# A change to a kernel

A Trainium2 kernel in raw Bass. Each change is traced through the code before it is run; then its result is given, and at the end why.

## The inputs

From the reference program:

~~~python
D_MODEL = 1024
BATCH = 1
SEQ = 256
DEPTH = 2
GRID_W = 64
CTX_LEN = 256
EPS = 1e-6
POOL_WINDOWS = (2, 4, 8, 16)
POOL_GROUPS = 4
POOL_GROUP_DIM = D_MODEL // 16
POOL_WIDTH = POOL_GROUPS * POOL_GROUP_DIM
SGU_CHUNK = 128
SGU_HEADS = 4
SGU_HEAD_DIM = D_MODEL // 16
SGU_WIDTH = SGU_HEADS * SGU_HEAD_DIM
NA_HEAD_DIM = 64
NA_HEADS = D_MODEL // 128
NA_WIDTH = NA_HEADS * NA_HEAD_DIM
NA_KH = 8
NA_KW = 16
ROPE_THETA = 10000.0
N_BRANCH = 3
D_FF = 4 * D_MODEL
P_END = POOL_WIDTH
U_END = P_END + SGU_WIDTH
VS_END = U_END + SGU_WIDTH
Q_END = VS_END + NA_WIDTH
K_END = Q_END + NA_WIDTH
V_END = K_END + NA_WIDTH
PROJ_COLS = V_END + N_BRANCH * D_MODEL
SPLIT_POINTS = (P_END, U_END, VS_END, Q_END, K_END, V_END)
N_MIXERS = 3
D_FF_2 = 4 * D_MODEL
NORM_EPS = 1e-6
ROPE_BASE = 10000.0
A_HEADS = 8
A_DQK = D_MODEL // (2 * A_HEADS)
A_DV = D_MODEL // A_HEADS
A_CHUNK = 128
A_IN = 2 * A_HEADS * A_DQK + A_HEADS * A_DV + D_MODEL + 4 * A_HEADS
SWA_HEADS = 16
def setup_inputs(seed=0):
    out = dict(first_inputs(seed))
    for name, value in second_inputs(seed + 1).items():
        if name != "x":
            out[name + "_2"] = value
    return out
def setup_inputs(seed=0):
    import zlib
    import numpy as np
    out = dict(_drawn_inputs(seed))
    spreads = {}
    factors = {'na_rpb': 7.042,
     'norm_mix_2': 6.592,
     'norm_ffn_2': 4.599,
     'mlstm_head_norm_2': 8.0,
     'swa_sink_2': 8.0,
     'final_norm_2': 2.797}
    for name, (base, spread) in spreads.items():
        noise = np.random.default_rng([zlib.crc32(name.encode()), seed]).standard_normal(out[name].shape)
        drawn = base * np.exp(spread * noise) if base else spread * noise
        out[name] = jnp.asarray(drawn.astype(out[name].dtype))
    for name, factor in factors.items():
        out[name] = (out[name] * factor).astype(out[name].dtype)
    return out
~~~

## The kernel

This version passes the check below. Parts that the changes do not touch are left out, as marked.

~~~python
from contextlib import ExitStack
import numpy as np
import concourse.bass as bass
from concourse import mybir
F32 = mybir.dt.float32
F32R = mybir.dt.float32r
ALU = mybir.AluOpType
ACT = mybir.ActivationFunctionType
AX_X = mybir.AxisListType.X
P = 128
D = 1024
KC = D // P
LAT = 256
CTX = 256
ALL = LAT + CTX
# ... lines 16 to 19 left out
HD = 64
QSCALE = HD ** -0.5
RPB_H, RPB_W = 15, 31
LN_EXP = "natural_log_exp_and_others"
# ... lines 24 to 29 stand in the diff
V_COND = 0
V_BMOD = V_COND + 2 * KC * 2
V_N1 = V_BMOD + 4 * 48
# ... lines 33 to 36 left out
V_GB = V_HN + MH
# ... lines 38 to 43 left out
def make_plan():
    phases = []
    hunits = []
    bank_of, nth = [], []
# ... lines 48 to 57 left out
    def phase(kind, tiles=(), units=0, mods=(), per=1, twice=(), at=None, splits=0, extra=None, banks=(0, 1, 2, 3), halves=(), spread=False, **kw):
        ph = dict(kind=kind, norm=n["norm"], head=n["head"], x=n["x"], s=n["s"], u=n["u"], mu=n["mu"], **kw)
        mods = list(mods)
        steps, rest = [], None
        for i, e in enumerate(tiles):
            st = dict(i=i, s=n["s"] if e is not None else None, u=n["u"], units=e or 0, mods=[], modu=None, modkey=None, parts=[], late=False,
                      half=i in halves, extra=(extra or {}).get(i, ()))
            n["s"] += e is not None
            add_units((e or 0) + len(st["extra"]), banks)
            if at is None or i in at:
                count = 2 if i in twice else per
                st["mods"], mods = mods[:count], mods[count:]
            st["parts"] = [(key, range(2 if spread else 4)) for key in st["mods"]]
            if rest is not None:
                st["parts"].append((rest, range(2, 4)))
            rest = st["mods"][-1] if spread and st["mods"] else None
            full = [key for key, ks in st["parts"] if key[2] and ks[-1] == 3]
            assert len(full) < 2 or kind == "mod0"
            if full:
                st["modu"], st["modkey"] = n["mu"], full[0]
                n["mu"] += 1
            steps.append(st)
        assert not mods and rest is None
        add_units(units, banks)
        n["x"] += splits
        ph.update(steps=steps, end=n["u"])
        if kind == "to_h":
# ... lines 85 to 90 stand in the diff
            n["sq"] += ph["squares"] != "first"
            n["sq7"] += ph["squares"] != "first"
        phases.append(ph)
        return ph
    def blocks(layer, first, last):
        return [(layer, b, half) for b in range(first, last) for half in range(2)]
# ... lines 97 to 101 left out
    for layer in range(4):
        block, l = layer // 2, layer % 2
        cols = ALL if l == 0 else LAT
        nt = cols // P
        base = dict(layer=layer, block=block, l=l, cols=cols)
# ... lines 107 to 109 left out
        n["norm"] += 1
        if block == 0:
            phase("b1_in", tiles=(nt, 2, nt, 2, 2, 2, 2, 4, 4), extra=small,
                  mods=blocks(0, 4, 8) if l == 0 else (), at=range(1, 9), **base)
            if layer == 1:
                phase("load_ctx", block=1)
# ... lines 116 to 125 stand in the diff
            phase("to_h", tiles=(2,) * 4, src="m", gate=2, name="m_out", **base)
        else:
            turns = lambda *cs: tuple(("rope", c) for c in cs)
            phase("s_in", tiles=(2, 2, 2, 4, 2), extra={2: turns(0, 1), 3: turns(8, 9), 4: turns(2, 3)}, **base)
            phase("s_heads", tiles=(2,), extra={0: turns(4, 5, 6, 7)}, banks=(0,), **base)
            n["head"] += 8
            k = n["turn"] % 4
# ... lines 133 to 150 stand in the diff
def build(nc, io):
    plan, bank_of, nth = make_plan()
    ctx = ExitStack()
    with ctx:
        def sb(name, shape, dtype=F32):
            return ctx.enter_context(nc.sbuf_tensor(name, shape, dtype))
        def sem(name):
            return ctx.enter_context(nc.semaphore(name))
        ring = sb("ring", [P, SLOTS, TILE])
# ... lines 160 to 174 stand in the diff
        ident_r = x0_l[:, 2, LAT:LAT + P]
        work = sb("work", [P, 6, 1024])
        scr = work[:, 1:3, :].rearrange("p b (q n) -> p b q n", q=2)
        pt = work[:, 0:4:3, :].rearrange("p b (q k n) -> p b q k n", q=2, k=4)
        aux = sb("aux", [P, A_SIZE])
        ident = sb("ident", [P, P])
        unit = sb("unit", [P, 5])
        final_w = sb("final_w", [P, KC])
        mean_d = unit[:, 1:2].broadcast_to([P, P])
# ... lines 184 to 186 left out
        mod = sb("mod", [P, 2, 48, 2])
        gain = sb("gain", [P, 2, 2, KC, 2])
# ... lines 189 to 206 left out
        PS = ctx.enter_context(nc.psum_tensor("PS", [P, 8, 512], F32))
# ... lines 208 to 213 left out
        gate = big[:, 12:16, :]
# ... lines 215 to 239 left out
        ssum = pt[:, 0, 0, :, :].rearrange("p b n -> p (b n)")
        nrm = scr[:, 1, :, :]
        weighted = (sqb[:, 0, 0:LAT], sqb[:, 1, 0:LAT], nrm[:, 1, 0:LAT])
        rs = pt[:, 1, 0, :, :].rearrange("p b n -> p (b n)")
# ... lines 244 to 249 left out
        s_mcol = sem("mod_columns_ready")
# ... lines 251 to 265 left out
        s_unit = sem("unit_done")
        s_free = [sem(f"bank_evacuated_{i}") for i in range(4)]
        s_silu = sem("silu_ready")
        s_silu_a = sem("silu_sigmoid")
        s_sq = sem("square_sum_ready")
        s_sqm = sem("mean_square_done")
        s_rstd = sem("inverse_deviation_ready")
        s_sq7 = sem("last_square_ready")
# ... lines 274 to 278 left out
        s_fsum = sem("final_squares_summed")
        s_fmean = sem("final_mean_square_done")
# ... lines 281 to 286 stand in the diff
        s_ff = sem("hidden_ready")
        s_bias = sem("bias_ready")
# ... lines 289 to 336 left out
        def view8(t):
            return t.rearrange("p (k n) -> p k n", k=8)
# ... lines 339 to 350 left out
        for ph in plan:
# ... lines 352 to 407 left out
        tiles, split_raw, mod_raw = [], {}, {}
# ... lines 409 to 420 left out
                    what, count = "mod", 1 + sum(x[0] == "mod" for x in tiles)
# ... lines 422 to 433 left out
        for ph in plan:
# ... lines 435 to 447 left out
        for ph in plan:
# ... lines 449 to 472 left out
        for ph in plan:
# ... lines 474 to 487 left out
        def wait_units(eng, n):
            for b in range(4):
                done = bank_of[:n].count(b)
                if done > 0:
                    eng.wait_ge(s_free[b], done)
        def wait_unit(eng, u):
            eng.wait_ge(s_free[bank_of[u]], nth[u] + 1)
        def norm_item(ph, j):
            parts = segs(ph["width"])
# ... lines 497 to 502 stand in the diff
            return sq_[:, c, :] if c < 8 else sk[:, c - 8, 0:LAT]
        def unit_parts(ph, i):
# ... lines 505 to 507 left out
            return pair, slice(c0 + P * qt, c0 + P * qt + P), slice(c0, ALL), tiles
# ... lines 509 to 533 left out
        mod_unit_of = {st["modkey"][:2]: st["modu"] for ph in plan for st in ph["steps"] if st["modkey"]}
        summed = {}
        for ph in plan:
# ... lines 537 to 540 left out
        before = None
        for ph in plan:
# ... lines 543 to 644 left out
        def _(pe):
            pe.wait_ge(s_vec, 48)
            def tile(st):
                pe.wait_ge(s_wl, 2 * st["s"] + 1)
                return w_h[:, st["s"] % 2, :], w_l[:, st["s"] % 2, :]
            def second_half(st):
                pe.wait_ge(s_wl, 2 * st["s"] + 2)
            def bank(u):
                if nth[u] > 0:
                    pe.wait_ge(s_free[bank_of[u]], nth[u])
                return PS[:, bank_of[u], :]
            def product(out, stat, mov, start, stop):
                kw = dict(skip_group_check=True)
                nc.tensor.matmul(out, stat[0], mov[0], start=start, stop=False, **kw)
                nc.tensor.matmul(out, stat[0], mov[1], start=False, stop=False, **kw)
                return nc.tensor.matmul(out, stat[1], mov[0], start=False, stop=stop, **kw)
# ... lines 661 to 670 left out
            def tokm(st, u, w, tt):
# ... lines 672 to 677 left out
                mm.then_inc(s_unit, 1)
            def both_parts(form, st, w, j, k):
                n = form.get("n", 256)
                if form["stays"]:
                    stat = [form.get("view", view8)(x)[:, k, P * j:P * j + P] for x in w]
                    mov = [x[:, k, 0:n] for x in (a_h, a_l)]
                    return (stat[0], mov[0]), (stat[1], mov[0]), (stat[0], mov[1])
                stat = [x[:, k, P * j:P * j + P] for x in (a_h, a_l)]
                mov = [view8(x)[:, k, :] for x in w]
                return (stat[0], mov[0]), (stat[0], mov[1]), (stat[1], mov[0])
            def first_tiles(need, *tiles):
                ws = [tile(st) for st, _ in tiles]
                outs = [[bank(st["u"] + j)[:, 0:form.get("n", 256)] for j in range(st["units"])] for st, form in tiles]
                def chunk(i, k):
                    st, form = tiles[i]
                    kw = dict(skip_group_check=True)
                    pe.wait_ge(s_xh, need + k + 1)
                    if k == KC // 2:
                        second_half(st)
                    for j in range(st["units"]):
                        a, b, _ = both_parts(form, st, ws[i], j, k)
                        nc.tensor.matmul(outs[i][j], a[0], a[1], start=(k == 0), stop=False, **kw)
                        nc.tensor.matmul(outs[i][j], b[0], b[1], start=False, stop=False, **kw)
                    pe.wait_ge(s_xl, need + k + 1)
                    for j in range(st["units"]):
                        c = both_parts(form, st, ws[i], j, k)[2]
                        mm = nc.tensor.matmul(outs[i][j], c[0], c[1], start=False, stop=(k == KC - 1), **kw)
                        if k == KC - 1:
                            mm.then_inc(s_unit, 1)
                joint = range(KC // 2) if len(tiles) == 2 else ()
                for k in joint:
                    for i in range(2):
                        chunk(i, k)
                for i, (st, _) in enumerate(tiles):
# ... lines 712 to 717 stand in the diff
            def row_products(st):
                for key in st["mods"]:
                    w, b, half = view4(raw_slot(pe, mod_raw[key])), key[1], key[2]
# ... lines 721 to 732 left out
            def first_squares():
# ... lines 734 to 737 left out
                mm.then_inc(s_sqm, 1)
            def mod_unit(st, columns=None):
                if st["modu"] is None or by_dots(st["modkey"]):
                    return
                key = st["modkey"]
                pe.wait_ge(s_mtile, mod_count[key])
                if st["modu"]:
                    pe.wait_ge(s_mcol, columns or st["modu"])
                for s in range(mod_vectors(st["modkey"])):
                    for c in range(4):
                        mm = nc.tensor.transpose(PS[:, 6 + s, P * c:P * c + P], acc_of(key)[:, s, P * c:P * c + P], ident[:, :])
                mm.then_inc(s_mcsum, 1)
# ... lines 750 to 759 left out
                tiles = s_in["steps"] if c not in (6, 7) else ph["steps"]
# ... lines 761 to 765 left out
            def small_unit(ph, u, what, i):
# ... lines 767 to 770 left out
                elif what == "pool":
# ... lines 772 to 779 left out
                    mm.then_inc(s_unit, 1)
                elif what == "wp":
                    wait_unit(pe, ph["steps"][4]["u"] + 2 + i)
                    wp = aux[:, A_WP + P * i:A_WP + P * i + P]
                    nc.tensor.matmul(bank(u)[:, 0:cols], wp, pooled[:, i, 0:cols],
                                     start=True, stop=True).then_inc(s_unit, 1)
                else:
# ... lines 787 to 801 left out
                    mm.then_inc(s_unit, 1)
            for ph in plan:
                kind, u = ph["kind"], ph["u"]
                cols = ph.get("cols")
                if kind == "mod0":
# ... lines 807 to 814 left out
                    mod_unit(b3, columns=1)
                    nc.tensor.transpose(PS[0:32, 5, 0:P], silu[:, :, :, :].rearrange("p b k v -> p (b k v)"), ident[:, :]
                                        ).then_inc(s_srow, 1)
# ... lines 818 to 824 stand in the diff
                            pe.wait_ge(s_sqctx, 1)
                            nc.tensor.matmul(PS[:, 5, 0:CTX], mean_d, ssum[:, LAT:ALL], start=True, stop=True
                                             ).then_inc(s_sqmc, 1)
                            w = LAT
                        pe.wait_ge(s_sq, ph["sq"] + 1)
                        nc.tensor.matmul(PS[:, 4, 0:w], mean_d, ssum[:, 0:w], start=True, stop=False)
                        pe.wait_ge(s_sq7, ph["sq7"] + 1)
                        nc.tensor.matmul(PS[:, 4, 0:w], mean_d, nrm[:, 0, 0:w], start=False, stop=True
                                         ).then_inc(s_sqm, 1)
# ... lines 834 to 838 left out
                elif kind == "b1_in":
                    steps = ph["steps"]
                    tok, chans = dict(stays=False), dict(stays=True, n=cols)
# ... lines 842 to 845 left out
                    for i, st in list(enumerate(steps))[1 + ph["l"]:]:
# ... lines 847 to 857 left out
                        for e, (what, j) in enumerate(st["extra"]):
                            small_unit(ph, u + st["units"] + e, what, j)
                        mod_unit(st)
# ... lines 861 to 867 stand in the diff
                            fm(st, st["u"] + c, w, slice(P * c, P * c + P), from_a, cols)
                        mod_unit(st)
                elif kind in ("mix", "post"):
# ... lines 871 to 1196 left out
        def _(act):
            act.wait_ge(s_vec, 48)
            steps = [0]
            def step(ins):
                steps[0] += 1
                ins.then_inc(s_act, 1)
                act.wait_ge(s_act, steps[0])
            def copy_unit(u, out, src_cols, func=ACT.Copy, m=P, **kw):
                act.wait_ge(s_unit, u + 1)
                nc.scalar.activation(out, PS[0:m, bank_of[u], src_cols], func, **kw).then_inc(s_free[bank_of[u]], 1)
# ... lines 1207 to 1210 left out
            def round_w(n):
                if n >= NSPLIT or n < rounded[0]:
                    return
                rounded[0] = n + 1
                raw = raw_slot(act, split_raw[n])
                if n >= 2:
                    act.wait_ge(*release[n - 2])
                for c in split_cols(n):
                    nc.scalar.activation(w_h[:, n % 2, c], raw[:, c], ACT.Copy).then_inc(s_wh, 1)
            def round_half(n, i):
                rounded[0] = n + i
                raw = raw_slot(act, split_raw[n])
                act.wait_ge(*release[n - 2])
                c = split_cols(n)[i]
                nc.scalar.activation(w_h[:, n % 2, c], raw[:, c], ACT.Copy).then_inc(s_wh, 1)
# ... lines 1226 to 1230 left out
            def round_hidden(ph, g):
# ... lines 1232 to 1237 left out
                nc.scalar.activation(hidden_pair(g)[0][:, :, 0:cols],
                                     hid[:, 4 * (g % 8):4 * (g % 8) + 4, 0:cols], ACT.Copy).then_inc(s_xh, 1)
            def rounded_norm(ph, j):
                k, parts = norm_item(ph, j)
                act.wait_ge(s_nrm, ph["nrm"] + j + 1)
                for s, c in parts:
# ... lines 1244 to 1249 stand in the diff
            for b in range(2):
                c0 = V_COND + b * 2 * KC
# ... lines 1252 to 1254 left out
            for ph in plan:
                kind, u = ph["kind"], ph["u"]
                cols = ph.get("cols")
                if kind == "mod0":
                    def copy_rows(i):
                        act.wait_ge(s_mtpe, 2 * i + 2)
                        nc.scalar.activation(mod_rows[:, i, :], PS[0:2, i, :], ACT.Copy).then_inc(s_mrow, 1)
# ... lines 1262 to 1264 left out
                    act.wait_ge(s_sqm, 1)
                    inverse_root(rs[:, 0:ALL], PS[:, 4, 0:ALL]).then_inc(s_rstd, 1)
# ... lines 1267 to 1269 left out
                elif kind == "norm":
                    n0 = ph["norm"]
                    w = ph["width"]
                    first = ph["squares"] == "first"
# ... lines 1274 to 1281 left out
                    if ph["squares"] == "joined":
                        act.wait_ge(s_sqmc, 1)
                        inverse_root(rs[:, LAT:ALL], PS[:, 5, 0:CTX]).then_inc(s_rctx, 1)
                        act.wait_ge(s_sqm, n0 + 1)
                        inverse_root(rs[:, 0:LAT], PS[:, 4, 0:LAT], unit[:, 4:5]).then_inc(s_rstd, 1)
                    elif not first:
                        act.wait_ge(s_sqm, n0 + 1)
                        inverse_root(rs[:, 0:w], PS[:, 4, 0:w]).then_inc(s_rstd, 1)
                    which, b = ph["which"], ph["block"]
                    if not ph["final"]:
                        act.wait_ge(s_mcol, mod_unit_of[ph["layer"], 6 * which + 3] + 1)
                    for k in range(0 if ph["final"] else KC):
# ... lines 1294 to 1299 stand in the diff
                        if ph["l"] == 0 and i == 3:
                            act.wait_ge(s_srow, 1)
                            step(nc.scalar.activation(silu_rows, PS[0:32, 5, 0:P], ACT.Copy))
# ... lines 1303 to 1312 left out
                        for j in range(st["units"]):
# ... lines 1314 to 1319 left out
                            elif i in (3, 4):
                                act.wait_ge(s_unit, u + j + 1)
                                nc.scalar.activation(
                                    qT[:, 2 * (i - 3) + j, 0:cols].rearrange("p (q n) -> p q n", n=P)[:, :, ::-1],
                                    PS[:, bank_of[u + j], 0:cols].rearrange("p (q n) -> p q n", n=P), ACT.Copy,
                                    scale=QSCALE).then_inc(s_free[bank_of[u + j]], 1)
                            elif i >= 7:
                                copy_unit(u + j, v_tm[:, j, 256 * (i - 7):256 * (i - 7) + 256], slice(0, 256))
# ... lines 1328 to 1333 stand in the diff
                elif kind == "to_h" and ph["src"] == "ff":
# ... lines 1335 to 1342 stand in the diff
                    nc.scalar.preload_act_table_set(EXP_TANH)
                    def exps(i):
# ... lines 1345 to 1349 left out
                        for a in range(2):
                            ins = nc.scalar.activation(scr[:, 0, a, 0:nk], PS[:, 4 + a, 0:nk], ACT.Exp,
                                                       bias=nmax[:, x % 2, a:a + 1],
# ... lines 1353 to 1397 left out
                elif kind == "post":
                    def round_y(c):
# ... lines 1400 to 1403 left out
                        nc.scalar.activation((m_h if c < 4 else a_h)[:, c, 0:cols], yT[:, c, 0:cols], ACT.Copy,
                                             scale=0.5).then_inc(s_xh, 1)
# ... lines 1406 to 1415 left out
                elif kind == "m_in":
                    for i, st, u in steps_of(ph):
# ... lines 1418 to 1433 left out
                        if i == 0:
                            act.wait_ge(s_unit, u + 1)
                            for j in range(4):
                                ins = nc.scalar.activation(G[:, j, :], PS[32 * j:32 * j + MH, bank_of[u], :], ACT.Identity,
                                                           bias=vec[32 * j:32 * j + MH, V_GB:V_GB + 1])
                            ins.then_inc(s_free[bank_of[u]], 1)
                            wait_unit(act, u)
                        for j in range(st["units"] if 1 <= i < 5 else 0):
                            copy_unit(u + j, (mq if i < 3 else mk)[:, 2 * ((i - 1) % 2) + j, :], slice(0, 512),
                                      scale=1.0 if i < 3 else QSCALE)
# ... lines 1444 to 1561 left out
        def _(dve):
            dve.wait_ge(s_vec, 48)
            steps = [0]
            def step(ins):
                steps[0] += 1
                ins.then_inc(s_dve, 1)
                dve.wait_ge(s_dve, steps[0])
# ... lines 1569 to 1573 left out
            def split_w(n):
                if n >= NSPLIT or n < split[0]:
                    return
                split[0] = n + 1
                for i, c in enumerate(split_cols(n)):
                    dve.wait_ge(s_wh, 2 * n + i + 1)
                    if n >= 2:
                        dve.wait_ge(*release[n - 2])
                    V.tensor_tensor(w_l[:, n % 2, c], ring[:, slot_of[split_raw[n]], c],
                                    w_h[:, n % 2, c].bitcast(F32), ALU.subtract).then_inc(s_wl, 1)
            def split_half(n, i):
                split[0] = n + i
                c = split_cols(n)[i]
                dve.wait_ge(s_wh, 2 * n + i + 1)
                V.tensor_tensor(w_l[:, n % 2, c], ring[:, slot_of[split_raw[n]], c],
                                w_h[:, n % 2, c].bitcast(F32), ALU.subtract).then_inc(s_wl, 1)
# ... lines 1590 to 1644 left out
            def mod_columns(st):
# ... lines 1646 to 1667 left out
                if b in (3, 9):
                    which = 0 if b == 3 else 1
# ... lines 1670 to 1699 left out
            def rotate(ph, u, c):
# ... lines 1701 to 1707 left out
                dve.wait_ge(s_unit, u + 1)
                V.tensor_tensor(tmp, tiles_of(PS[:, bank_of[u], 0:LAT]), sin, ALU.mult)
                step(V.tensor_tensor(x, x, cos, ALU.mult))
                V.tensor_tensor(x, x, tmp, ALU.add).then_inc(s_free[bank_of[u]], 1)
                wait_unit(dve, u)
            def sine_part(u, r):
                dve.wait_ge(s_unit, u + 1)
                if r >= 2:
                    dve.wait_ge(s_rot, r - 1)
                V.tensor_tensor(turned[:, r % 2, :], PS[:, bank_of[u], 0:LAT], aux[:, A_ROPE + LAT:A_ROPE + 2 * LAT],
                                ALU.mult).then_inc(s_free[bank_of[u]], 1)
# ... lines 1719 to 1737 left out
            def rest_norm(ph, j):
                k, parts = norm_item(ph, j)
                dve.wait_ge(s_xh, ph["x"] + j + 1)
                for s, c in parts:
                    ins = V.scalar_tensor_tensor(
                        out=a_l[:, k, c], in0=nrm[:, j % 2, c],
# ... lines 1744 to 1749 stand in the diff
                    scaled(ph, KC + j + 1)
                    rest_norm(ph, KC + j)
                    rest_norm(ph, KC + j + 1)
            def normed_gate_input(ph):
# ... lines 1754 to 1758 left out
                sq = pt[:, 0, :, :, :].rearrange("p a b n -> p (a b n)").rearrange("p (t n) -> p t n", t=4)[:, 0:nt, :]
# ... lines 1760 to 1766 left out
                V.tensor_tensor(x, x, inv.unsqueeze(2).broadcast_to([P, nt, 256]), ALU.mult).then_inc(s_sgu, 1)
            def small_unit(ph, u, what, c):
# ... lines 1769 to 1772 left out
                elif what == "wp":
                    dve.wait_ge(s_unit, u + 1)
# ... lines 1775 to 1777 left out
                    V.scalar_tensor_tensor(out=m_l[:, c, 0:cols], in0=src, scalar=vec[:, v:v + 1],
                                           in1=hi.bitcast(F32), op0=ALU.mult, op1=ALU.subtract
                                           ).then_inc(s_free[bank_of[u]], 1)
                else:
                    dve.wait_ge(s_unit, u + 1)
# ... lines 1783 to 1793 left out
            for ph in plan:
# ... lines 1795 to 1800 left out
                    mod_tile(b3["mods"][0], b3, [None, None])
                    mod_columns(b1)
                    mod_tile(b3["mods"][1], b3, [None, None])
# ... lines 1804 to 1809 left out
                elif kind == "norm":
                    n0, w = ph["norm"], ph["width"]
                    first = ph["squares"] == "first"
                    if not ph["final"] and not first:
                        split_w(ph["s"] + 1)
                    if ph["squares"] == "joined":
                        dve.wait_ge(s_mcol, mod_unit_of[2, 3] + 1)
                        step(V.tensor_tensor(gain[:, 0, 0, :, 0], gain[:, 0, 0, :, 0], vec[:, V_FIN:V_FIN + KC], ALU.mult))
                        dve.wait_ge(s_rctx, 1)
                    dve.wait_ge(s_rstd, n0 + 1)
                    if not ph["final"]:
                        dve.wait_ge(s_mcol, mod_unit_of[ph["layer"], 6 * ph["which"] + 3] + 1)
                    if ph["final"]:
# ... lines 1823 to 1827 left out
                        V.scalar_tensor_tensor(out=h[:, KC - 1, 0:LAT], in0=h[:, KC - 1, 0:LAT], scalar=last_gain,
                                               in1=rs[:, 0:LAT], op0=ALU.mult, op1=ALU.mult).then_inc(s_fin, 1)
# ... lines 1830 to 1832 left out
                    for k in range(KC):
                        rest_norm(ph, k)
                        if k + 2 < KC:
                            scaled(ph, k + 2)
                        if first and k == 0:
# ... lines 1838 to 1843 stand in the diff
                            context_norm(plan[plan.index(ph) - 1], CTX_CHUNKS[i])
                        if ph["l"] == 1 and i == 2:
# ... lines 1846 to 1855 left out
                elif kind == "mix":
                    n = len(ph["heads"])
                    tiles, per = ph["steps"], n // 4
                    s0, lat0 = ph["s"], n - 8
                    def rowmax(i):
# ... lines 1861 to 1864 left out
                        if nk == ALL:
                            dve.wait_ge(s_bias, nbias(ph, i - lat0) + 1)
                            add = bias[:, :, LAT * (i % 2):LAT * (i % 2) + LAT]
# ... lines 1868 to 1932 left out
                elif kind == "post":
# ... lines 1934 to 1941 left out
                    for i, st, u in steps_of(ph):
# ... lines 1943 to 1945 left out
                        for j in range(4 if i >= 3 else 0):
                            c = 4 * (i - 3) + j
                            wait_unit(dve, gate_unit(c))
                            dve.wait_ge(s_unit, u + j + 1)
                            gt, y = gate_a[:, c, 0:cols], yT[:, c, 0:cols]
                            V.scalar_tensor_tensor(out=gt, in0=gt, scalar=1.0, in1=PS[:, bank_of[u + j], 0:cols],
                                                   op0=ALU.add, op1=ALU.mult).then_inc(s_free[bank_of[u + j]], 1)
                            if c >= 4:
                                wait_unit(dve, u + j)
                                dve.wait_ge(s_ys, KC * ph["l"] + c + 1)
                                V.tensor_tensor(y, y, gt, ALU.add).then_inc(s_y47, 1)
# ... lines 1957 to 1959 left out
                elif kind == "to_h":
                    dve.wait_ge(s_mcol, mod_unit_of[ph["layer"], 2 * ph["gate"] + 1] + 1)
                    if ph["src"] == "m":
                        dve.wait_ge(s_hfin, KC)
                    if ph["src"] == "ff" and ph["layer"] == 1:
# ... lines 1965 to 1973 stand in the diff
                            for s, cc in segs(cols):
                                ins = V.scalar_tensor_tensor(
                                    out=h[:, c, cc], in0=PS[:, bank_of[u + j], cc],
                                    scalar=mod[:, ph["layer"] % 2, 8 * ph["gate"] + c, s:s + 1],
                                    in1=h[:, c, cc], op0=ALU.mult, op1=ALU.add)
                            ins.then_inc(s_free[bank_of[u + j]], 1)
                            if ph["src"] == "ff" and ph["layer"] == 1:
                                wait_unit(dve, u + j)
# ... lines 1982 to 1993 stand in the diff
                elif kind == "m_in":
                    def scan_rows(d):
# ... lines 1996 to 2173 left out
                def step(ins):
                    steps[0] += 1
                    ins.then_inc(s_pool, 1)
                    pool.wait_ge(s_pool, steps[0])
# ... lines 2178 to 2320 left out
    for base in (0, HD):
# ... lines 2322 to 2358 left out
    for cc, cx in (("c", "c_ctx"), ("c_2", "c_ctx_2")):
# ... lines 2360 to 2401 left out
~~~

## The check

Each version is built for the chip and then run in the instruction-level simulator with its race detector on. The run must end, and the outputs must be finite and agree with the reference within bounds. A version can fail by a data race, a semaphore race, a deadlock, NaN or inf, wrong values, a read of memory that it has not written, or a refusal by the build. The simulator fills memory that was never written with NaN and refuses most reads of bytes that still belong to an earlier tile.

## Change 1, to the kernel above

~~~diff
--- before.py
+++ after.py
@@ -24,6 +24,8 @@
 EXP_TANH = "exp_and_others"
 RPB_WIN = 5 * RPB_W + GRID
 SLOTS = 4
+RAW_FIRST = (0, 1, 2, 3)
+URAW = ALL + 2
 TILE = 2048
 MH = 8
 MDV = D // MH
@@ -85,6 +87,7 @@
             hunits[:] = [st["u"] + c for st in steps for c in range(st["units"])]
         if kind == "norm":
             ph["hunits"] = list(hunits)
+            ph["raw"] = False
             ph["squares"] = {0: "first", 4: "joined"}.get(n["norm"], "layer")
             ph["sq"], ph["sq7"], ph["nrm"] = n["sq"], n["sq7"], n["nrm"]
             n["nrm"] += KC * ph["passes"]
@@ -116,10 +119,9 @@
             heads = ([("ctx", h) for h in range(8)] if l == 0 else []) + [("lat", h) for h in range(8)]
             phase("mix", tiles=(2, 2, 4) * 4 + (2,), halves=(2, 5, 8, 11), banks=(0, 1, 2), heads=heads, **base)
             n["head"] += len(heads)
-            phase("post", tiles=(2, 2, 2, 4, 4), splits=KC, mods=blocks(0, 8, 9) if l == 0 else (),
+            phase("post", tiles=(2, 2, 2, 4, 4), splits=KC, mods=blocks(0, 8, 10) if l == 0 else (),
                   heads=heads, **base)
-            phase("to_h", tiles=(2,) * 4, src="y", gate=2, name="w_o",
-                  mods=blocks(0, 9, 10) if l == 0 else (), **base)
+            phase("to_h", tiles=(2,) * 4, src="y", gate=2, name="w_o", **base)
         elif l == 0:
             phase("m_in", tiles=(1,) + (2,) * 4 + (4,), halves=(0,), mods=blocks(2, 9, 10), at=(3, 4), **base)
             phase("m_heads", tiles=(2, 4, 2, 4, 2, 4, 2), banks=(0, 1, 2), splits=KC, **base)
@@ -133,18 +135,20 @@
             phase("to_h", tiles=(2,) * 4, src="attn", gate=2, name="s_out",
                   banks=tuple((2, 3, 0, 1)[(j - k) % 4] for j in range(4)), **base)
         phase("norm", final=False, which=1, width=cols, passes=1, splits=KC, **base)
+        phases[-1]["raw"] = layer in RAW_FIRST
         n["norm"] += 1
         spread = layer == 1
         in_ff1, at1, in_ff2, at2 = {
-            0: (blocks(0, 10, 12) + blocks(1, 0, 8), range(16), blocks(1, 8, 12) + blocks(2, 2, 5) + blocks(2, 0, 2), range(16)),
-            1: (blocks(2, 5, 7) + [(2, 7, 0)], range(1, 15, 3), [(2, 7, 1)] + blocks(2, 8, 9), range(0, 9, 4)),
-            2: (blocks(2, 10, 12) + blocks(3, 0, 6), range(16), blocks(3, 6, 12), range(12)),
+            0: (blocks(0, 10, 12) + blocks(1, 0, 8), range(2, 16), blocks(1, 8, 12) + blocks(2, 2, 5) + blocks(2, 0, 2), range(16)),
+            1: (blocks(2, 5, 7) + [(2, 7, 0)], range(4, 14, 2), [(2, 7, 1)] + blocks(2, 8, 9), range(0, 9, 4)),
+            2: (blocks(2, 10, 12) + blocks(3, 0, 6), range(2, 16), blocks(3, 6, 12), range(12)),
             3: ((), (), (), ())}[layer]
-        phase("ff1", tiles=(2,) * 16, mods=in_ff1, at=at1, twice=(3, 7, 11, 15) if layer == 0 else (), spread=spread, **base)
+        phase("ff1", tiles=(2,) * 16, mods=in_ff1, at=at1, twice={0: (3, 5, 7, 9, 11, 13), 2: (5, 11)}.get(layer, ()), spread=spread, **base)
         phase("to_h", tiles=((0,) * 7 + (4,)) * 2, splits=16, mods=in_ff2, at=at2, twice=(2, 6) if layer == 0 else (), spread=spread, src="ff", gate=5, name="ff2", **base)
         if layer == 0:
             phases[-1]["steps"][-1]["late"] = True
         if layer == 3:
+            assert all(ph["raw"] for ph in phases if ph["kind"] == "norm" and ph["which"] == 1 and ph["layer"] in RAW_FIRST)
             phase("norm", final=True, which=2, width=LAT, passes=1, **base)
             n["norm"] += 1
     return phases, bank_of, nth
@@ -160,15 +164,19 @@
         w_h = sb("w_h", [P, 2, TILE], F32R)
         w_l = sb("w_l", [P, 2, TILE], F32R)
         h = sb("h", [P, KC, ALL])
+        a_h = sb("a_h", [P, KC, 512], F32R)
+        a_l = sb("a_l", [P, KC, 512], F32R)
         with nc.sbuf_tensor("hid", [P, 32, 512], F32) as hid:
             pass
         m_h = sb("m_h", [P, KC, 512], F32R)
         m_l = sb("m_l", [P, KC, 512], F32R)
+        with nc.sbuf_tensor("raw_h", [P, KC, URAW], F32R) as raw_h, nc.sbuf_tensor("raw_l", [P, KC, URAW], F32R) as raw_l:
+            pass
         big = sb("big", [P, 16, 512])
-        a_h = sb("a_h", [P, KC, 512], F32R)
-        a_l = sb("a_l", [P, KC, 512], F32R)
+        sb("raw_tail", [P, 32])
         bias = sb("bias", [P, 2, 512])
         windows = sb("windows", [P, MH, RPB_WIN])
+        shifted = sb("shifted", [P, 4, 2])
         with nc.sbuf_tensor("x0_h", [P, 4, 512], F32R) as x0_h, nc.sbuf_tensor("x0_l", [P, 4, 512], F32R) as x0_l:
             pass
         mask_r = x0_l[:, 3, :].rearrange("p (q n) -> p q n", q=2)
@@ -281,6 +289,9 @@
         s_frs = sem("final_inverse_deviation_ready")
         s_hfin = sem("latents_final_normed")
         s_nrm = sem("normed_ready")
+        s_rawh = sem("unnormed_rounded")
+        s_rawl = sem("unnormed_split")
+        s_scaledu = sem("unit_scaled_by_deviation")
         s_dve = sem("dve_step")
         s_act = sem("act_step")
         s_pool = sem("pool_step")
@@ -497,6 +508,14 @@
             return j % KC, (parts if ph["passes"] == 1 else parts[j // KC:j // KC + 1])
         def segs(width):
             return [(0, slice(0, LAT))] + ([(1, slice(LAT, ALL))] if width == ALL else [])
+        def raw_count(ph):
+            return (KC + 1) * sum(layer in RAW_FIRST for layer in range(ph["layer"]))
+        def raw_units(ph):
+            return sum((2 if layer % 2 == 0 else 4) for layer in RAW_FIRST if layer < ph["layer"])
+        def raw_cols(s):
+            return slice(0, LAT) if s == 0 else slice(LAT + 2, ALL + 2)
+        def norm_after(ph):
+            return plan[plan.index(ph) + 1]
         def rope_chunk(ph, c):
             if ph["block"] == 0:
                 return (qT if c < 4 else kT)[:, c % 4, 0:LAT]
@@ -712,6 +731,30 @@
                     for k in range(len(joint), KC):
                         chunk(i, k)
                     mod_unit(st)
+            def raw_tiles(ph, tiles):
+                n0, norm = raw_count(ph), plan[plan.index(ph) - 1]
+                w, wide = norm["width"], norm["width"] == ALL
+                for i, st in enumerate(tiles):
+                    ws = tile(st)
+                    outs = [bank(st["u"] + c)[:, 0:LAT + 2] for c in range(2)]
+                    for k in range(KC):
+                        if k == KC // 2:
+                            second_half(st)
+                        pe.wait_ge(s_rawl, n0 + k + 2)
+                        for c in range(2):
+                            stat = [view8(x)[:, k, P * c:P * c + P] for x in ws]
+                            mm = product(outs[c], stat, [x[:, k, 0:LAT + 2] for x in (raw_h, raw_l)], k == 0, k == KC - 1)
+                            if wide:
+                                mm = product(PS[:, 5, LAT * c:LAT * c + LAT], stat,
+                                             [x[:, k, LAT + 2:ALL + 2] for x in (raw_h, raw_l)],
+                                             k == 0 and c == 0, k == KC - 1)
+                            if k == KC - 1:
+                                mm.then_inc(s_unit, 1)
+                        if i == 0 and k == (1 if wide else 2):
+                            pe.wait_ge(s_sq7, norm["sq7"] + 1)
+                            nc.tensor.matmul(PS[:, 4, 0:w], mean_d, nrm[:, 0, 0:w], start=True, stop=True
+                                             ).then_inc(s_sqm, 1)
+                    mod_unit(st)
             def stay_awake(n, spare_bank=7):
                 for _ in range(n):
                     nc.tensor.transpose(PS[:, spare_bank, 0:P], ident[:, :], ident[:, :])
@@ -818,7 +861,7 @@
                     pe.wait_ge(s_const, CONST)
                 elif kind == "norm":
                     w = ph["width"]
-                    if ph["squares"] == "first":
+                    if ph["squares"] == "first" or ph["raw"]:
                         pass
                     else:
                         if ph["squares"] == "joined":
@@ -861,7 +904,12 @@
                 elif kind == "ff1":
                     steps, chans = ph["steps"], dict(stays=True, n=cols)
                     together = 2 if ph["l"] == 1 else 1
-                    first_tiles(ph["x"] - KC, *((st, chans) for st in steps[:together]))
+                    if ph["layer"] in RAW_FIRST:
+                        raw_tiles(ph, steps[:together])
+                        first_tiles(ph["x"] - KC, (steps[together], chans))
+                        together += 1
+                    else:
+                        first_tiles(ph["x"] - KC, *((st, chans) for st in steps[:together]))
                     for st in steps[together:]:
                         w = tile(st)
                         for c in range(2):
@@ -1244,6 +1292,26 @@
                     ins = nc.scalar.activation(a_h[:, k, c], nrm[:, j % 2, c], ACT.Identity,
                                                bias=mod[:, ph["layer"] % 2, 24 * ph["which"] + k, s:s + 1])
                 ins.then_inc(s_xh, 1)
+            def round_raw(ph, c):
+                if c == 0:
+                    act.wait_ge(s_mcol, mod_unit_of[ph["layer"], 9] + 1)
+                wait_unit(act, ph["steps"][c // 2]["u"] + c % 2)
+                if c == 0:
+                    shift = mod[:, ph["layer"] % 2, 24:24 + KC, 0:1 + (ph["l"] == 0)]
+                    if ph["l"]:
+                        shift = shift.broadcast_to([P, KC, 2])
+                    nc.scalar.activation(raw_h[:, :, LAT:LAT + 2], shift, ACT.Copy).then_inc(s_rawh, 1)
+                for s, cc in segs(ph["cols"]):
+                    ins = nc.scalar.activation(raw_h[:, c, raw_cols(s)], h[:, c, cc], ACT.Copy,
+                                               scale=gain[:, ph["layer"] % 2, 1, c, s:s + 1])
+                ins.then_inc(s_rawh, 1)
+            def shifted_relu(ph, i):
+                act.wait_ge(s_scaledu, raw_units(ph) + i + 1)
+                u = ph["steps"][i // 2]["u"] + i % 2
+                for s, cc in segs(ph["cols"]):
+                    x = hid[:, i, cc]
+                    ins = nc.scalar.activation(x, x, ACT.Relu, bias=shifted[:, i, s:s + 1])
+                ins.then_inc(s_free[bank_of[u]], 1)
             def load_rows(hh):
                 nc.scalar.dma_start(decay_rows[hh % 2], rows_dram[hh, :, :].partition_broadcast(P)
                                     ).then_inc(s_rows[hh % 2], 16)
@@ -1294,6 +1362,15 @@
                         rounded_norm(ph, k)
                         if first and k == 5:
                             round_w(1)
+                        if ph["raw"]:
+                            if ph["l"] == 1 and k == 1:
+                                round_w(ph["s"] + 2)
+                                shifted_relu(norm_after(ph), 0)
+                                shifted_relu(norm_after(ph), 1)
+                            elif ph["l"] == 1 and k in (4, 6):
+                                round_half(ph["s"] + 3, k // 2 - 2)
+                            elif ph["l"] == 0 and k in (4, 5):
+                                round_half(ph["s"] + 2, k - 4)
                 elif kind == "b1_in":
                     nt = cols // P
                     for i, st, u in steps_of(ph):
@@ -1328,6 +1405,10 @@
                 elif kind == "ff1":
                     for i, st, u in steps_of(ph):
                         for c in range(2):
+                            if ph["layer"] in RAW_FIRST and i < 1 + ph["l"]:
+                                if i == ph["l"]:
+                                    shifted_relu(ph, 2 * i + c)
+                                continue
                             copy_unit(u + c, hid[:, 2 * i + c, 0:cols], slice(0, cols), ACT.Relu)
                         if i == 12:
                             round_hidden(ph, 0)
@@ -1335,8 +1416,12 @@
                     for i, st, u in steps_of(ph):
                         round_hidden(ph, i + 1)
                 elif kind == "to_h":
+                    raw = ph["layer"] in RAW_FIRST
                     for i, st, u in steps_of(ph):
-                        pass
+                        for c in range(2 * i - 2, 2 * i) if raw and i else ():
+                            round_raw(ph, c)
+                    for c in (6, 7) if raw else ():
+                        round_raw(ph, c)
                 elif kind == "mix":
                     n = len(ph["heads"])
                     tiles, per, y0 = ph["steps"], n // 4, KC * ph["l"]
@@ -1744,6 +1829,29 @@
                         scalar=mod[:, ph["layer"] % 2, 24 * ph["which"] + k, s:s + 1],
                         in1=a_h[:, k, c].bitcast(F32), op0=ALU.add, op1=ALU.subtract)
                 ins.then_inc(s_xl, 1)
+            def rest_raw(ph, c):
+                n0 = raw_count(ph)
+                if c == 0:
+                    dve.wait_ge(s_rawh, n0 + 1)
+                    shift = mod[:, ph["layer"] % 2, 24:24 + KC, 0:1 + (ph["l"] == 0)]
+                    if ph["l"]:
+                        shift = shift.broadcast_to([P, KC, 2])
+                    V.tensor_tensor(raw_l[:, :, LAT:LAT + 2], shift, raw_h[:, :, LAT:LAT + 2].bitcast(F32), ALU.subtract
+                                    ).then_inc(s_rawl, 1)
+                dve.wait_ge(s_rawh, n0 + c + 2)
+                for s, cc in segs(ph["cols"]):
+                    ins = V.scalar_tensor_tensor(out=raw_l[:, c, raw_cols(s)], in0=h[:, c, cc],
+                                                 scalar=gain[:, ph["layer"] % 2, 1, c, s:s + 1],
+                                                 in1=raw_h[:, c, raw_cols(s)].bitcast(F32), op0=ALU.mult, op1=ALU.subtract)
+                ins.then_inc(s_rawl, 1)
+            def scale_unit(ph, i):
+                u = ph["steps"][i // 2]["u"] + i % 2
+                dve.wait_ge(s_unit, ph["steps"][i // 2]["u"] + 2 if ph["l"] == 0 else u + 1)
+                V.tensor_copy(shifted[:, i, :], PS[:, bank_of[u], LAT:LAT + 2])
+                for s, cc in segs(ph["cols"]):
+                    src = PS[:, bank_of[u], 0:LAT] if s == 0 else PS[:, 5, LAT * i:LAT * i + LAT]
+                    ins = V.tensor_tensor(hid[:, i, cc], src, rs[:, cc], ALU.mult)
+                ins.then_inc(s_scaledu, 1)
             def context_norm(ph, chunks):
                 for j in chunks[::2]:
                     scaled(ph, KC + j)
@@ -1838,6 +1946,21 @@
                             split_half(0, 1)
                         elif first and k == 5:
                             split_w(1)
+                        if ph["raw"]:
+                            if ph["l"] == 1 and k == 1:
+                                scale_unit(norm_after(ph), 0)
+                                scale_unit(norm_after(ph), 1)
+                                split_w(ph["s"] + 2)
+                            elif k == KC - 1:
+                                if ph["l"] == 0:
+                                    for i in range(2):
+                                        scale_unit(norm_after(ph), i)
+                                        split_half(ph["s"] + 2, i)
+                                else:
+                                    split_half(ph["s"] + 3, 0)
+                                    scale_unit(norm_after(ph), 2)
+                                    scale_unit(norm_after(ph), 3)
+                                    split_half(ph["s"] + 3, 1)
                 elif kind == "b1_in":
                     for i, st, u in steps_of(ph):
                         if ph["l"] == 1 and i in CTX_CHUNKS:
@@ -1965,9 +2088,12 @@
                         fin = vec[:, V_FIN:V_FIN + KC]
                         step(V.tensor_tensor(final_w[:, :], fin, fin, ALU.mult))
                         step(V.tensor_scalar(final_w[:, :], final_w[:, :], EPS, None, ALU.add))
+                    raw = ph["src"] != "ff" and ph["layer"] in RAW_FIRST
                     for i, st, u in steps_of(ph):
                         if ph["src"] == "ff" and i + 1 < 16:
                             rest_hidden(ph, i + 1)
+                        for c in range(2 * i - 2, 2 * i) if raw and i else ():
+                            rest_raw(ph, c)
                         for j in range(st["units"]):
                             c = (2 * i + j) if ph["src"] != "ff" else 4 * (i // 8) + j
                             dve.wait_ge(s_unit, u + j + 1)
@@ -1982,12 +2108,19 @@
                                 weighted_square(c)
                             elif c == KC - 1:
                                 wait_unit(dve, u + j)
-                                V.tensor_tensor(nrm[:, 0, 0:cols], h[:, c, 0:cols], h[:, c, 0:cols], ALU.mult
-                                                ).then_inc(s_sq7, 1)
+                                square = nrm[:, 0, 0:cols]
+                                ins = V.tensor_tensor(square, h[:, c, 0:cols], h[:, c, 0:cols], ALU.mult)
+                                if raw:
+                                    step(ins)
+                                    dve.wait_ge(s_sq, norm_after(ph)["sq"] + 1)
+                                    ins = V.tensor_tensor(square, square, ssum[:, 0:cols], ALU.add)
+                                ins.then_inc(s_sq7, 1)
                             if st["late"]:
                                 key = st["parts"][-1][0]
                                 last = [None, None] if j == 0 else last
                                 mod_tile(key, st, last, range(j, j + 1))
+                    for c in (6, 7) if raw else ():
+                        rest_raw(ph, c)
                 elif kind == "ff1":
                     for _ in steps_of(ph):
                         pass
~~~

### Trace

1. Diff, in order.
 - Constants `RAW_FIRST=(0,1,2,3)` and `URAW=514`.
 - Plan: flag `ph["raw"]`; (0,9,·) moves from `to_h` to `post`; ff1 `at`/`twice` change.
 - SBUF: `a_h`/`a_l` move before `hid`; `raw_h`/`raw_l` alias `big` plus `raw_tail`; `shifted` is new.
 - Semaphores `s_rawh`, `s_rawl`, `s_scaledu`, with counting helpers.
 - PE: `raw_tiles` (unit banks, banks 5 and 4); norm skips its mean; ff1 calls `raw_tiles`, then `first_tiles`.
 - ACT: `round_raw` in `to_h`; `shifted_relu` and early rounding in norm and ff1.
 - DVE: `rest_raw`, `scale_unit`, early splits, and a folded last square.

2. Plan counts. Layer 0 ff1 has 4+16=20 mods; `range(2,16)` gives 14 steps and six `twice` steps make 20. Layer 2 has 16 mods; 14+2=16. Layer 1 has 5 mods at 4,6,8,10,12, and each spread remainder lands at 5,7,...,13. `post` has 4 mods over 5 tiles. A pair of consecutive mods holds exactly one half-1 key, so `len(full) < 2` holds. Every `assert not mods and rest is None` passes.

3. Space and aliasing. `hid` is 65536 bytes; `m_h`, `m_l` and `big` are 16384+16384+32768 = 65536, the same span as before. `raw_h` and `raw_l` are 8*514*4 = 16448 each, 32896 together; `big` plus `raw_tail` is 32768+128 = 32896. They fit exactly. Growth is 128+32 bytes. `raw_*` therefore overlaps `hid[16:32]`, and `hid[0:4]` overlaps `m_h` chunks 0..3.

4. Does `raw_h` overwrite live data in `big`? The first write follows `wait_unit(act, ...)` on unit 0 of `to_h`. For src "y", unit 0 consumes all rounded chunks in `m_*`/`a_*`, so the last reads of `gate_a`, which lies in `big`, are finished. For "m" and "attn" the operand lines are left out. On the other side, `hid[16]` is written at ff1 step 8, after an `s_unit` that PE posts behind all raw matmuls; the Trainium skill's TensorE page says matmuls complete in program order. `hid[0:2]` (at l=1 `hid[0:4]`) is written by `scale_unit` after a raw unit, hence after the `to_h` matmuls that read `m_h`. No visible overlap in time remains.

5. Who writes each raw column before PE reads it? Columns 0:256 come from s=0, 258:514 from s=1, and 256:258 from the shift written once at c=0 over all eight k. For l=1 the shift is broadcast to two columns and 258: is not read. All are filled. `s_rawh` gets 1+8 per layer, and `raw_count` is 9 per earlier layer. PE's wait `n0 + k + 2` at k=0 needs shift and chunk 0; at k=7 it needs n0+9, the total. Layer 3 starts at 27. These counts agree.

6. Are gain and shift ready? ACT waits `s_mcol` for `mod_unit_of[layer, 9]`: layer 0 in `post`, 1 in layer 0's ff2, 2 in `m_in`, 3 in layer 2's ff2. Shift blocks 6,7 precede 9 in each order. DVE's `rest_raw` follows ACT's `s_rawh`. All are produced before that `to_h` evacuation.

7. PSUM bits in bank 5. The start flag is `k == 0 and c == 0`. By the Trainium skill's PSUM page, that clears the whole bank, so the c=1 half finds clear bits and overwrites, then accumulates. c=0 is not restarted later. For collisions, `scale_unit` at l=0 waits for `u + 2`, both units, and the increment sits on the last bank-5 matmul of each. DVE thus reads after PE's last write there. Nothing else in this norm uses bank 5. Unit outputs of 258 columns fit a bank.

8. Mean. DVE now does `step(ins)`, waits `s_sq` at `sq + 1`, adds `ssum` in place, and increments `s_sq7`. PE's one matmul into bank 4 with start and stop both true replaces two. `s_sqm` still rises once per norm. `nrm[:, 0]` is overwritten by `scaled` only after `s_rstd`, which follows that matmul. `s_sq` comes from the seven earlier squares, whose inputs DVE has already released. No cycle is visible.

9. Does the arithmetic hold? W·(h·gain·rs + shift) equals rs·W·(h·gain) + W·shift, and `rs` varies only along tokens, the free axis of these units. `shifted[:, i, s]` is the per-partition bias, taken from column LAT+s. Relu matches the old `copy_unit`.

10. Wide schedule, layer 0, with S the first ff1 split. DVE splits S+1 at norm start. PE raw tile 0 uses S; `first_tiles` uses S+1. ACT `round_half(S+2, 0/1)` at k=4,5 waits release[S], the raw tile, which needs the eight raw chunks finished before norm. DVE at k=7 scales and splits. ACT releases raw units at ff1 i=0. PE step 1 uses the two other banks, so no wait returns to it.

11. Narrow schedule, layer 1. Raw tiles use S and S+1 and four banks. At k=1 ACT rounds S+2 after release[S], then waits `s_scaledu` at `raw_units` = 2, so 3 and 4. DVE at k=1 scales units 0,1, needing PE's step 0, then splits S+2, whose rounding ACT issued before its relu waits. PE's `first_tiles` on units 4,5 needs the banks of units 0,1, freed by these relus. ACT's S+3 halves at k=4,6 wait release[S+1], raw tile 1, already independent. DVE at k=7 splits half 0, scales 2,3, splits half 1; ACT frees them at ff1 i=1. PE step 3 follows. This closes.

12. Does `to_h` deadlock? At step 1 ACT waits for units 0,1 evacuated in DVE's step 0; DVE's step 1 then waits for ACT. The trailing 6,7 are handled after the loop on both. Acyclic.

13. Operand checks. `ACT.Copy` gets a `[P,1]` scale pointer; the skill allows a pointer scale on ACTIVATE. DVE reads one PSUM input per instruction in `scale_unit`. Moving operands are 258 and 256 columns. `shifted` is copied on DVE before the `s_scaledu` increment on a later DVE instruction. Its reuse next layer follows `s_free` through PE.

14. Ring order and moved mods. No mod is queued at steps 0,1 (wide) or 0..3 (narrow), so early roundings of S+2 and S+3 need at most four slots, which `SLOTS = 4` holds. Whether `post` calls `mod_unit` at tile 3 is in left-out lines.

15. Weighing. No printed line gives a fault. The riskiest access is DVE's read of bank 5 beside PE's writes, closed by the wait for `u + 2`; next is the `raw_h` write over `big`, closed by `wait_unit` on the first `to_h` unit. The residue lies in left-out operand lines. The forecast is a pass.

Verdict before the run: it passes the check (chance of passing: 73 in 100).

### Result

The version passed the check. It also gave the right result on a Trainium2 chip.

## Why change 1 passed

A near version failed with a data race:

~~~text
RaceCondition: Single-core race (core 0)
READ(a_h) without proper synchronization with prior op WRITE(a_h) which is Activation instruction #225, but this READ is only synchronized with Activation instructions through #221.
Prior Instruction I-15112 : ACT Activation wait:S[normed_ready]>=9 out=[dt.float32r@a_h_set:[[4096, 128], [1, 256]]] in=[dt.float32@work_set+2048:[[6144, 128], [1, 256]], dt.float32@mod_set+48:[[192, 128], [1, 1]], 1, 0] func=ActivationFunctionType.Identity 
[cut]
~~~

From that version to this one (the hunks that bear on the fault; 7 others are left out):

~~~diff
--- before.py
+++ after.py
@@ -906,4 +907,6 @@
                     if ph["layer"] in RAW_FIRST:
                         raw_tiles(ph, steps[:together])
+                        first_tiles(ph["x"] - KC, (steps[together], chans))
+                        together += 1
                     else:
                         first_tiles(ph["x"] - KC, *((st, chans) for st in steps[:together]))
~~~

The place that could most easily break is the first ordinary ff1 tile after `raw_tiles`. That function waits on `s_rawl`, never on `s_xh` or `s_xl`, so it tells PE nothing about `a_h`. The passing version runs `first_tiles(ph["x"] - KC, (steps[together], chans))` next. There `pe.wait_ge(s_xh, need + k + 1)` precedes each chunk's `a_h` products and `pe.wait_ge(s_xl, need + k + 1)` precedes its `a_l` product. By chunk 7 all eight are ordered, and later tiles follow on the same queue.

The near version lacks that call and goes straight to the `fm` loop. Its message names an unsynchronised READ of `a_h`. The prior write is I-15112, with `normed_ready` at least 9 and bias `mod_set+48`. Element 48 is parity 0, column 24, s=0: chunk 0 of layer 0's second norm, written by `rounded_norm`. The reader is cut; likely it is PE's `fm` at step 1. Before the change, `first_tiles` on the opening steps gave this order.

The deciding rule, that a read must be ordered after the write, comes from the message; the missing wait is read from `raw_tiles` and the printed ff1 loop, since the body of `fm` is left out.

The trace in hindsight. The forecast was right, but the trace never closed the deciding risk. Steps 10 and 11 place `first_tiles` after the raw tile and check weights and banks, yet no step quotes its `s_xh` or `s_xl` waits or asks what orders PE's `a_h` reads. Step 15 ranks bank 5 as riskiest; the near run was stopped at `a_h`. 

Steps 10 and 11 assume the bank rotation in the left-out `add_units`. Step 14 rests on left-out ring code, and steps 4 and 14 name left-out operand and `mod_unit` lines. The pass settles those doubts for the simulator, and the chip run gave the right result.

To carry over. When a change replaces the first consumer of a buffer by one that reads another buffer, check that the next reader of the old buffer is still ordered after its producer's write.
